# A change to a kernel

A Trainium2 kernel in raw Bass. Each change is traced through the code before it is run; then its result is given, and at the end why.

## The inputs

From the reference program:

~~~python
D_MODEL = 1024
BATCH = 1
SEQ = 1024
DEPTH = 1
DEC_BATCH = 1
DEC_SEQ = 64
PAST_LEN = 512
CHUNK = 64
Q_BLOCK = 128
D_LRU = 1024
N_LRU_HEADS = 8
LRU_HEAD = D_LRU // N_LRU_HEADS
CONV_W = 4
LRU_C = 8.0
N_HEADS = 8
N_KV_HEADS = 2
HEAD_DIM = 128
GROUP = N_HEADS // N_KV_HEADS
D_ATT = N_HEADS * HEAD_DIM
KV_DIM = N_KV_HEADS * HEAD_DIM
N_IDX_HEADS = 8
IDX_DIM = 64
TOPK_MAX = 256
D_MIX = D_LRU + D_ATT
IN_SPLITS = (D_LRU, D_LRU, D_ATT, KV_DIM, KV_DIM, D_ATT, N_IDX_HEADS * IDX_DIM, IDX_DIM, N_IDX_HEADS)
IN_OFFSETS = (1024, 2048, 3072, 3328, 3584, 4608, 5120, 5184)
D_IN = 5192
EPS = 1e-6
kernel_name = "hybrid_rglru_dsa_stream_step"
_drawn_inputs = setup_inputs
def setup_inputs(seed: int = 0) -> dict:
    key = jax.random.key(seed)
    ks = jax.random.split(key, 24)
    f32 = jnp.float32
    nrm = lambda k, s, sc: jax.random.normal(k, s, f32) * sc
    u = jax.random.uniform(ks[20], (DEPTH, D_LRU), f32, 0.9, 0.999)
    p = u ** (1.0 / LRU_C)
    lru_lambda = jnp.log(p) - jnp.log1p(-p)
    return {
        "x_prompt": nrm(ks[0], (BATCH, SEQ, D_MODEL), 1.0),
        "x_sample": nrm(ks[1], (DEC_BATCH, DEC_SEQ, D_MODEL), 1.0),
        "c_prompt": nrm(ks[2], (BATCH, D_MODEL), 1.0),
        "c_sample": nrm(ks[3], (DEC_BATCH, D_MODEL), 1.0),
        "cache_k": nrm(ks[4], (DEPTH, DEC_BATCH, PAST_LEN, N_KV_HEADS, HEAD_DIM), 1.0),
        "cache_v": nrm(ks[5], (DEPTH, DEC_BATCH, PAST_LEN, N_KV_HEADS, HEAD_DIM), 1.0),
        "cache_idx_k": nrm(ks[6], (DEPTH, DEC_BATCH, PAST_LEN, IDX_DIM), 1.0),
        "state_lru_h": nrm(ks[7], (DEPTH, DEC_BATCH, D_LRU), 0.5),
        "state_conv": nrm(ks[8], (DEPTH, DEC_BATCH, CONV_W - 1, D_LRU), 1.0),
        "w_mod": nrm(ks[9], (DEPTH, D_MODEL, 3 * D_MODEL), 0.5 * D_MODEL ** -0.5),
        "b_mod": nrm(ks[10], (DEPTH, 3 * D_MODEL), 0.02),
        "g_norm": 1.0 + nrm(ks[11], (DEPTH, D_MODEL), 0.02),
        "w_in": nrm(ks[12], (DEPTH, D_MODEL, D_IN), D_MODEL ** -0.5),
        "conv_w": nrm(ks[13], (DEPTH, CONV_W, D_LRU), CONV_W ** -0.5),
        "conv_b": nrm(ks[14], (DEPTH, D_LRU), 0.02),
        "w_r": nrm(ks[15], (DEPTH, N_LRU_HEADS, LRU_HEAD, LRU_HEAD), LRU_HEAD ** -0.5),
        "b_r": nrm(ks[16], (DEPTH, N_LRU_HEADS, LRU_HEAD), 0.02),
        "w_i": nrm(ks[17], (DEPTH, N_LRU_HEADS, LRU_HEAD, LRU_HEAD), LRU_HEAD ** -0.5),
        "b_i": nrm(ks[18], (DEPTH, N_LRU_HEADS, LRU_HEAD), 0.02),
        "lru_lambda": lru_lambda,
        "g_a": 1.0 + nrm(ks[19], (DEPTH, D_LRU), 0.02),
        "g_b": 1.0 + nrm(ks[21], (DEPTH, D_ATT), 0.02),
        "w_out": nrm(ks[22], (DEPTH, D_MIX, D_MODEL), D_MIX ** -0.5),
        "g_final": 1.0 + nrm(ks[23], (D_MODEL,), 0.02),
    }
def setup_inputs(seed=0):
    import zlib
    import numpy as np
    out = dict(_drawn_inputs(seed))
    spreads = {}
    factors = {'g_norm': 2.771, 'b_r': 8.0, 'b_i': 7.042, 'g_a': 8.0, 'g_b': 8.0, 'g_final': 2.902}
    for name, (base, spread) in spreads.items():
        noise = np.random.default_rng([zlib.crc32(name.encode()), seed]).standard_normal(out[name].shape)
        drawn = base * np.exp(spread * noise) if base else spread * noise
        out[name] = __import__('jax').numpy.asarray(drawn.astype(out[name].dtype))
    for name, factor in factors.items():
        out[name] = (out[name] * factor).astype(out[name].dtype)
    return out
~~~

## The kernel

This version passes the check below. Parts that the changes do not touch are left out, as marked.

~~~python
import concourse.bass as bass
import concourse.mybir as mybir
import numpy as np
from concourse.alu_op_type import AluOpType as ALU
F32 = mybir.dt.float32
F32R = mybir.dt.float32r
BF16 = mybir.dt.bfloat16
ACT = mybir.ActivationFunctionType
AX = mybir.AxisListType
P = 128
D = 1024
KT = D // P
# ... lines 13 to 15 left out
TP = S0 + T_SAMPLE
NCH = 3
CH = TP // NCH
CHUNK = 64
PAST = 512
NKEY = T_PROMPT + PAST + T_SAMPLE
NH, NKV, GROUP = 8, 2, 4
# ... lines 23 to 25 left out
NEG = -3.4028234663852886e38
TAKEN = -3.0e38
BIAS = -1.0e30
SM_SCALE = P ** -0.5
IW_SCALE = (NH * IDX) ** -0.5
NT = 9
ROUND_ONE_TILES = (7, 6, 5, 4, 3, 2)
# ... lines 33 to 35 left out
J_IQ, J_Q, J_K, J_V, J_LRU, J_ZB, J_END = 1, 5, 13, 15, 17, 33, 41
S_LRU, S_ZB = 17, 49
SETS_PER_STEP = 4
def tile_at(i):
    return (i * P, P) if i < NT - 1 else (S0, T_SAMPLE)
def keys_of(i):
    return (0, P * (i + 1)) if i < NT - 1 else (T_PROMPT, PAST + T_SAMPLE)
def pieces_of(i):
    n = keys_of(i)[1]
    if n <= 512:
        return [(0, n)]
    return [(0, n // 2), (n // 2, n - n // 2)]
def score_at(i):
    if i == NT - 1:
        return sum(P * (t + 1) for t in range(2, 8))
    return sum(P * (t + 1) for t in range(2, i))
def bias_at(i):
    return sum(P * (t + 1) for t in range(min(i, NT - 1)))
# ... lines 54 to 60 stand in the diff
    k0, n = keys_of(i)
    return [(k0 + P * t, min(P, n - P * t)) for t in range((n + P - 1) // P)]
OUT_ORDER = [(0, 0), (1, 0), (2, 0), (3, 0), (0, 1), (1, 1)]
# ... lines 64 to 69 stand in the diff
def attention_order():
    steps = [("head", u) for u in range(GROUP)] + [("turn", 0)]
# ... lines 72 to 74 left out
        for _ in range(min(n, INSIDE * KT - fills)):
# ... lines 76 to 80 left out
    for a, (i, g) in enumerate(PASSES):
        kts = len(key_tiles(i))
        more = a + 1 < len(PASSES)
        heads = [("head", u) for u in range(GROUP * (a + 1), GROUP * (a + 2))] if more else []
        at_once = -(-GROUP // max(1, kts - 3))
        for t in range(kts):
# ... lines 87 to 100 left out
            heads = heads[at_once:]
# ... lines 102 to 108 left out
MOD_CH = 2 * D // MOD_CHUNKS
EARLY_TILES = (0, 1, 2, 3)
# ... lines 111 to 120 stand in the diff
        return nc.alloc_semaphore(name)
    base = (nc.sbuf_base + 31) // 32 * 32
    def at(name, shape, dt, off):
# ... lines 124 to 132 left out
        def take(self, name, shape, dt):
            t = at(name, shape, dt, self.end)
            self.end += nbytes(shape, dt)
            assert self.end <= nc.sbuf_usable_end, (name, self.end)
            return t
    keep = Zone(base)
# ... lines 139 to 148 left out
    soft = keep.take("soft", [P, 4, KT], F32)
    ssq = keep.take("ssq", [P, 3, NT], F32)
    norm_v = keep.take("norm_v", [P, NT], F32)
    norm_q = keep.take("norm_q", [P, NT], F32)
# ... lines 153 to 158 stand in the diff
    lasts_t = keep.take("lasts_t", [64, P], F32)
    hsq = keep.take("hsq", [P, TP], F32)
    zone_scores = keep.end
    scores = keep.take("scores", [P, SCORES], F32)
    zone_h = keep.end
    zh = Zone(zone_h)
    h_hi = zh.take("h_hi", [P, KT, TP], F32R)
    h_lo = zh.take("h_lo", [P, KT, TP], F32R)
# ... lines 167 to 174 left out
    w_hi = zw.take("w_hi", [P, 2, KT, P], F32R)
    w_lo = zw.take("w_lo", [P, 2, KT, P], F32R)
    zone_s = zw.end
    zs = Zone(zone_s)
    stage = zs.take("stage", [P, 2, TP], F32)
# ... lines 180 to 187 left out
    ik_lo = z.take("ik_lo", [P, NKEY], F32R)
# ... lines 189 to 194 stand in the diff
    conv_hi = z.take("conv_hi", [P, TP], F32R)
# ... lines 196 to 200 left out
    mult = z.take("mult", [P, TP], F32)
# ... lines 202 to 210 left out
    k_hi = zx.take("k_hi", [P, NKV, NKEY], F32R)
    k_lo = zx.take("k_lo", [P, NKV, NKEY], F32R)
# ... lines 213 to 216 left out
    k_raw = z.take("k_raw", [P, NKV, NKEY], F32)
# ... lines 218 to 221 left out
    q_raw = z.take("q_raw", [P, NH, P], F32)
    pt_lo = z.take("pt_lo", [P, 2, 512], F32R)
    q_hi = z.take("q_hi", [P, NH, P], F32R)
    q_lo = z.take("q_lo", [P, NH, P], F32R)
    diag_b = z.take("diag_b", [P, 4, P], F32)
    zone_bias = z.end
    bias = z.take("bias", [P, BIASES], BF16)
# ... lines 229 to 233 left out
    probs_a = z.take("probs_a", [P, 4, D], F32)
    diag_a = z.take("diag_a", [P, 4, P], F32)
    probs_c = at("probs_c", [P, 8, 2 * P], F32, zone_scores)
    probs_b = at("probs_b", [P, 4, D], F32, zone_wsplit)
    z = Zone(zone_h)
    woa_hi = z.take("woa_hi", [P, KT, D], F32R)
# ... lines 240 to 246 stand in the diff
    wob_lo = z.take("wob_lo", [P, KT, D], F32R)
# ... lines 248 to 258 left out
    ps = nc.alloc_psum_tensor("ps", [P, 8, 512], F32)
# ... lines 260 to 266 left out
    def f32(ap):
        return ap.bitcast(F32)
# ... lines 269 to 279 left out
    w_lo_done = sem("w_lo_done")
    set_ready = sem("set_ready")
    set_read = sem("set_read")
# ... lines 283 to 309 left out
    iq_done = sem("iq_done")
    iw_done = sem("iw_done")
    ik_out = sem("ik_out")
# ... lines 313 to 318 stand in the diff
    kv_t = sem("kv_t")
# ... lines 320 to 349 left out
    ck_t = sem("ck_t")
# ... lines 351 to 356 stand in the diff
    bias_done = sem("bias_done")
    q_in = [sem(f"q_in{i}") for i in range(2)]
    q_hi_done = sem("q_hi_done")
    q_lo_done = sem("q_lo_done")
    zb_in = [sem(f"zb_in{i}") for i in range(2)]
    qk_ready = sem("qk_ready")
    logits = sem("logits")
    max_neg = sem("max_neg")
    exp_done = sem("exp_done")
# ... lines 366 to 378 left out
    wo_in = [sem(f"wo_in{i}") for i in range(2)]
    wo_hi_done = sem("wo_hi_done")
# ... lines 381 to 397 left out
    def split3(k, w_part_hi, w_part_lo, x_hi, x_lo, out, first, last):
        nc.tensor.matmul(out, w_part_hi, x_hi, start=first, stop=False)
        nc.tensor.matmul(out, w_part_hi, x_lo, start=False, stop=False)
        return nc.tensor.matmul(out, w_part_lo, x_hi, start=False, stop=last)
    block = nc.Block()
    with block:
        @block.sync
        def _(sp):
# ... lines 406 to 477 left out
                    sp.dma_start(kv_dst[m - 1][1], kv_rows[0:T_SAMPLE, (m - 1) % 2, 8, :]).then_inc(kv_out[(m - 1) % 2], 16)
# ... lines 479 to 485 stand in the diff
            sp.dma_start(kv_dst[3][0], kv_rows[:, 1, 0:8, :]).then_inc(kv_out[1], 16)
# ... lines 487 to 548 left out
            def load_wo(k):
                if k < 2:
                    sp.wait_ge(w_lo_done, J_END)
                elif k < KT + 2:
                    sp.wait_ge(wo_lo_done, k - 1)
                else:
                    sp.wait_ge(wob_lo_done, k - KT - 1)
                sp.dma_start(wo_raw[:, k % 2, :], w_out[k]).then_inc(wo_in[k % 2], 16)
            def load_q(p_):
                i, g = PASSES[p_]
# ... lines 559 to 564 stand in the diff
                    sp.wait_ge(q_lo_done, p_ - 1)
                heads = slice(GROUP * g, GROUP * (g + 1))
                sp.dma_start(q_raw[:, heads, 0:rows_],
                             q_s[heads, :, t0:t0 + rows_].rearrange("h p t -> p h t")).then_inc(q_in[g], 16)
            def load_zb(p_):
# ... lines 570 to 576 left out
                heads = slice(GROUP * g, GROUP * (g + 1))
# ... lines 578 to 593 left out
            for p_, (i, g) in enumerate(PASSES):
# ... lines 595 to 602 stand in the diff
                if p_ + 2 < len(PASSES):
# ... lines 604 to 649 left out
        def _(pool):
# ... lines 651 to 657 left out
            def split_w(j, slot, width=P):
                pool.wait_ge(w_hi_done, j + 1)
                pool.tensor_tensor(w_lo[:, slot, :, 0:width], w_raw[:, slot, :, 0:width],
                                   f32(w_hi[:, slot, :, 0:width]), ALU.subtract).then_inc(w_lo_done, 1)
            split_w(0, 0, 72)
            split_w(1, 1)
            for k in POOL_LOW:
                pool.wait_ge(h_hi_done, k + 1)
# ... lines 666 to 672 stand in the diff
                split_w(j, j % 2)
            def split_gates(i):
                pool.wait_ge(gw_hi_done, i + 1)
                pool.tensor_tensor(gw_lo[:, :, :], gw_raw[:, :, :], f32(gw_hi[:, :, :]), ALU.subtract).then_inc(gw_lo_done, 1)
# ... lines 677 to 699 left out
            def scale_zb(m):
                slot = (J_ZB + m) % 2
# ... lines 702 to 707 stand in the diff
            square_hidden(7)
            for m in range(1, KT):
# ... lines 710 to 712 left out
                if m == 3:
                    pool.wait_ge(v_hi_done, 2)
                    pool.tensor_tensor(v_lo[:, 0:12, :], v_raw[:, 0:12, :], f32(v_hi[:, 0:12, :]),
                                       ALU.subtract).then_inc(v_lo_done, 1)
                    pool.tensor_tensor(v_lo[0:T_SAMPLE, 12, :], v_raw[0:T_SAMPLE, 12, :],
# ... lines 718 to 737 stand in the diff
                if kind == "head":
# ... lines 739 to 747 stand in the diff
                elif kind == "out":
                    t0, r = tile_at(PASSES[n][0])
                    pool.wait_ge(o_sq_done, n + 1)
                    pool.tensor_tensor(o_sq[:, 0:2 * r], o_sq[:, 0:2 * r], o_sq[:, 2 * r:4 * r], ALU.add).then_inc(osum, 1)
# ... lines 752 to 758 left out
        def _(act):
# ... lines 760 to 769 left out
            def root(n, rows_=P, cols=slice(0, NT)):
                act.wait_ge(rs_step, 6 * n + 1)
                nc.scalar.activation(norm_q[0:rows_, cols], norm_v[0:rows_, cols], ACT.Sqrt).then_inc(rs_sqrt, 1)
# ... lines 773 to 793 left out
            def split_w(slot, loads, s_before=None, width=P):
                act.wait_ge(w_landed[slot], loads * 16)
                if s_before is not None:
                    act.wait_ge(set_ready, s_before)
                nc.scalar.activation(w_hi[:, slot, :, 0:width], w_raw[:, slot, :, 0:width], ACT.Copy).then_inc(w_hi_done, 1)
# ... lines 799 to 803 left out
            def read_set(s, dst, func, m=P, bias=None):
                for c in range(NCH):
                    act.wait_ge(set_ready, s * 3 + (c + 1))
                    b = 3 * (read_set.parity) + c
                    d = dst[0:m, CH * c:CH * (c + 1)]
                    if bias is None:
                        x = nc.scalar.activation(d, ps[0:m, b, 0:CH], func)
                    else:
                        x = nc.scalar.activation(d, ps[0:m, b, 0:CH], func, bias=bias)
                    x.then_inc(set_read, 1)
                read_set.parity = 1 - read_set.parity
# ... lines 815 to 823 left out
            for m in range(4):
# ... lines 825 to 827 left out
                if m >= 2:
                    act.wait_ge(iq_done, 4 * (m - 1))
                read_set(j, stage[:, j % 2, :], ACT.Copy)
                split_w(j % 2, (j + 2) // 2 + 1, 3 * j + 3)
            for u, (i, h, p_) in enumerate(INDEX_UNITS):
# ... lines 833 to 858 stand in the diff
                nc.scalar.activation(kv_rows[:, slot, 0:4, :], ps[:, 6, :].rearrange("p (t w) -> p t w", w=P),
                                     ACT.Copy).then_inc(kv_read, 1)
# ... lines 861 to 936 left out
            def read_zb(m, s):
                slot = (J_ZB + m) % 2
                act.wait_ge(staged[slot], 16 * (m // 2) + 80)
                read_set(s, stage[:, slot, :], ACT.Silu)
# ... lines 941 to 948 stand in the diff
                if m == 3:
                    act.wait_ge(v_in, 48)
                    nc.scalar.activation(v_hi[:, 0:12, :], v_raw[:, 0:12, :], ACT.Copy).then_inc(v_hi_done, 1)
                    nc.scalar.activation(v_hi[0:T_SAMPLE, 12, :], v_raw[0:T_SAMPLE, 12, :], ACT.Copy).then_inc(v_hi_done, 1)
                if m == 5:
# ... lines 954 to 957 left out
                    nc.scalar.activation(lasts_t[:, :], ps[0:64, 7, 0:P], ACT.Copy).then_inc(lasts_read, 1)
                    act.wait_ge(k_in, 64)
                    for g in range(NKV):
                        act.wait_ge(ck_t, g + 1)
# ... lines 962 to 979 stand in the diff
                if e >= 2:
                    act.wait_ge(proj_ready, e - 1)
# ... lines 982 to 1005 stand in the diff
                elif kind == "turn":
# ... lines 1007 to 1057 left out
        def _(pe):
# ... lines 1059 to 1098 left out
            def project(j, s, slot, width=P, first=False):
                pe.wait_ge(w_lo_done, j + 1)
                for c in range(NCH):
                    if not first:
                        pe.wait_ge(set_read, s * 3 + (c + 1 - 6))
                    out = ps[0:width, 3 * project.parity + c, 0:CH]
                    for k in range(KT):
                        cols = slice(CH * c, CH * (c + 1))
                        x = split3(k, w_hi[:, slot, k, 0:width], w_lo[:, slot, k, 0:width],
                                   h_hi[:, k, cols], h_lo[:, k, cols], out, k == 0, k == KT - 1)
                    x.then_inc(set_ready, 1)
                project.parity = 1 - project.parity
# ... lines 1111 to 1147 left out
            for u, (i, h, p_) in enumerate(INDEX_UNITS):
                t0, rows_ = tile_at(i)
                off, n = pieces_of(i)[p_]
                k0 = keys_of(i)[0] + off
                if u >= 2:
                    pe.wait_ge(relu_done, u - 1)
                out = ps[0:rows_, 6 + u % 2, 0:n]
# ... lines 1155 to 1161 stand in the diff
                slot = (J_K + m) % 2
                pe.wait_ge(set_read, 3 * (J_K + m) + 3)
# ... lines 1164 to 1220 left out
            for g in range(NKV):
                pe.wait_ge(ssa_read if g == 0 else lasts_read, 2 if g == 0 else 1)
                for t in range(4):
# ... lines 1224 to 1231 stand in the diff
                wh, wl = (woa_hi, woa_lo) if half == 0 else (wob_hi, wob_lo)
                b = 2 if e < INSIDE else 2 * ((e - INSIDE) % 4)
                for q in range(2):
                    cols = slice(512 * q, 512 * (q + 1))
# ... lines 1236 to 1238 left out
            def probs_of(u):
                if u >= GROUP * SMALL_PASS:
                    return probs_c[:, u % 8, :]
# ... lines 1242 to 1266 stand in the diff
                    rows_, kr = tile_at(i)[1], key_tiles(i)[t][1]
# ... lines 1268 to 1276 left out
                elif kind == "mix":
                    p_, t = TURNS[n]
                    i, g = PASSES[p_]
                    rows_ = tile_at(i)[1]
# ... lines 1281 to 1286 stand in the diff
                    kt, cols = key // P, slice(P * g, P * (g + 1))
                    split3(0, v_hi[0:kr, kt, cols], v_lo[0:kr, kt, cols], pt_hi[0:kr, n % 2, 0:GROUP * rows_],
# ... lines 1289 to 1340 left out
        def _(dve):
# ... lines 1342 to 1435 left out
            for m in range(4):
                j = J_IQ + m
                src = stage[:, j % 2, :]
                dve.wait_ge(set_read, 3 * j + 3)
                V.tensor_copy(iq_parts[lower, 2 * m, :], src[lower]).then_inc(iq_done, 1)
                V.tensor_copy(iq_parts[upper, 2 * m + 1, :], src[upper]).then_inc(iq_done, 1)
                dve.wait_ge(iq_done, 4 * m + 2)
                V.tensor_tensor(iq_parts[upper, 2 * m, :], src[lower], f32(iq_parts[lower, 2 * m, :]),
# ... lines 1444 to 1466 stand in the diff
                         best[0:tile_at(i)[1], min(i, 8) - 2, :]) for i in tiles}
                dve.wait_ge(select, before)
                V.memset(held, 0.0)
                for i in tiles:
                    V.max(w[i][1], w[i][0]).then_inc(select, 1)
                dve.wait_ge(select, before + len(tiles))
# ... lines 1473 to 1484 stand in the diff
            def col(v, i):
# ... lines 1486 to 1494 left out
            def lru_step(i, last):
# ... lines 1496 to 1516 left out
                done = 2 * len(EARLY)
                for tiles in LATE:
# ... lines 1519 to 1524 stand in the diff
            n_select += PER_STEP * KT
# ... lines 1526 to 1540 stand in the diff
            dve.wait_ge(kv_out[1], 64)
            dve.wait_ge(ya_out, 129)
            dve.wait_ge(select, n_select)
# ... lines 1544 to 1546 left out
            for i in (0, 1):
                end = bias_at(i) + P * (i + 1)
# ... lines 1549 to 1554 left out
            def probs_of(u):
                if u >= GROUP * SMALL_PASS:
                    return probs_c[:, u % 8, :]
                return probs_a[:, u % 8, :] if u % 8 < 4 else probs_b[:, u % 8 - 4, :]
# ... lines 1559 to 1578 left out
            for kind, n in attention_order():
                if kind == "head":
                    p_ = n // GROUP
                    i, g = PASSES[p_]
                    rows_, keys = tile_at(i)[1], keys_of(i)[1]
                    dve.wait_ge(qk_ready, n + 1)
# ... lines 1585 to 1591 stand in the diff
                    dve.wait_ge(logits, n + 1)
                    V.tensor_scalar(small[0:rows_, 1, c:c + 1], small[0:rows_, 0, c:c + 1], -SM_SCALE, None,
                                    ALU.mult).then_inc(max_neg, 1)
# ... lines 1595 to 1643 left out
            for t in range(NT):
# ... lines 1645 to 1657 left out
                V.tensor_tensor(y, w, x_res[r, t % 2, :], ALU.add).then_inc(out_step, 1)
                dve.wait_ge(fin_sq, t + 1)
                inv_rms(4 + t, ssq[:, 0, :], rstd[:, 0, :], rows_, slice(t, t + 1))
                V.scalar_tensor_tensor(y, y, rstd[r, 0, t:t + 1], gf_rows[r, :], ALU.mult, ALU.mult).then_inc(fin_done, 1)
# ... lines 1662 to 1667 stand in the diff
        "state_conv", "w_mod", "b_mod", "g_norm", "w_in", "conv_w", "conv_b", "w_r", "b_r", "w_i", "b_i",
# ... lines 1669 to 1688 left out
~~~

## The check

Each version is built for the chip and then run in the instruction-level simulator with its race detector on. The run must end, and the outputs must be finite and agree with the reference within bounds. A version can fail by a data race, a semaphore race, a deadlock, NaN or inf, wrong values, a read of memory that it has not written, or a refusal by the build. The simulator fills memory that was never written with NaN and refuses most reads of bytes that still belong to an earlier tile.

## Change 1, to the kernel above

~~~diff
--- before.py
+++ after.py
@@ -54,7 +54,22 @@
 SCORES = score_at(NT - 1) + PAST + T_SAMPLE
 BIASES = bias_at(NT - 1) + PAST + T_SAMPLE
 INDEX_TILES = (7, 6, 5, 4, 3, 2, 8)
-INDEX_UNITS = [(i, h, p) for i in INDEX_TILES for h in range(NH) for p in range(len(pieces_of(i)))]
+POOL_TILES = (3, 8)
+def index_units():
+    parts = [[(i, h, p) for i in INDEX_TILES if (i in POOL_TILES) == pool for h in range(NH)
+              for p in range(len(pieces_of(i)))] for pool in (False, True)]
+    spread = [((n + 0.5) / len(part), unit) for part in parts for n, unit in enumerate(part)]
+    return [unit for _, unit in sorted(spread)]
+INDEX_UNITS = index_units()
+def units_before(u):
+    pool = INDEX_UNITS[u][0] in POOL_TILES
+    return sum((i in POOL_TILES) == pool for i, _, _ in INDEX_UNITS[:u])
+POOL_UNITS = sum(i in POOL_TILES for i, _, _ in INDEX_UNITS)
+DVE_UNITS = len(INDEX_UNITS) - POOL_UNITS
+Q_INSIDE = 2
+Q_STEPS = [(b, c, k) for b in range(Q_INSIDE) for c in range(NCH) for k in range(KT)]
+def q_step_after(u):
+    return Q_STEPS[u // 2] if u % 2 and u // 2 < len(Q_STEPS) else None
 PASSES = [(i, g) for i in (2, 8, 3, 4, 5, 6, 7, 1, 0) for g in range(NKV)]
 SMALL_PASS = PASSES.index((1, 0))
 def key_tiles(i):
@@ -64,6 +79,7 @@
 for _t in range(4, NT):
     OUT_ORDER += [(_t, 0), (_t - 2, 1)]
 OUT_ORDER += [(NT - 2, 1), (NT - 1, 1)]
+WO_PASS = 4
 INSIDE = 2
 FILL_AFTER = {SMALL_PASS: 1, SMALL_PASS + 1: 2, SMALL_PASS + 2: 2, SMALL_PASS + 3: 4}
 FILL_BEFORE = {SMALL_PASS + 1: 1, SMALL_PASS + 2: 3}
@@ -111,10 +127,14 @@
 LATE_TILES = (4, 5, 6, 7, 8)
 POOL_LOW = (2, 5)
 SHARED_ROUNDS = TOPK_S // 8
-Q_ROUNDS = 14
+Q_ROUNDS = 12
 TOPK_ROUNDS = TOPK_P // 8
+FIRST_TILES = (7, 6)
+FIRST_ROUNDS = (7, 7, 7, 6, 6, 6)
+FIRST_SELECTION = 1 + max(units_before(u) for u, (i, _, _) in enumerate(INDEX_UNITS) if i in FIRST_TILES)
+BEFORE_LRU = (ROUND_ONE_TILES, (5, 4, 3, 2))
 EARLY = (5, 4, 3, 2)
-LATE = ((7, 6), (7, 6))
+LATE = ((7, 6), (7, 6, 3, 2))
 PER_STEP = 2 * (len(EARLY) + sum(len(tiles) for tiles in LATE))
 def build(nc, a):
     def sem(name):
@@ -153,6 +173,7 @@
     norm_t = keep.take("norm_t", [P, NT], F32)
     rstd = keep.take("rstd", [P, 3, NT], F32)
     iw = keep.take("iw", [P, NT, NH], F32)
+    small = keep.take("small", [P, 4, 8], F32)
     best = keep.take("best", [P, 7, 8], F32)
     held = soft[:, 0, 0:1]
     lasts = keep.take("lasts", [P, 8, 8], F32)
@@ -189,6 +210,7 @@
     relu = z.take("relu", [P, 3, 512], F32)
     ikw_rows = z.take("ikw_rows", [P, NT, 72], F32)
     cache_ik = z.take("cache_ik", [P, 4, IDX], F32)
+    relu_pool = z.take("relu_pool", [P, 2, 512], F32)
     z = Zone(zone_x)
     padded = z.take("padded", [P, TP + 4], F32)
     conv = z.take("conv", [P, TP], F32)
@@ -240,7 +262,6 @@
     woa_lo = z.take("woa_lo", [P, KT, D], F32R)
     zone_pt = z.end
     pt_hi = z.take("pt_hi", [P, 2, 512], F32R)
-    small = z.take("small", [P, 4, 8], F32)
     wo_raw = at("wo_raw", [P, 2, D], F32, zone_w)
     z = Zone(zone_x)
     wob_hi = z.take("wob_hi", [P, KT, D], F32R)
@@ -313,6 +334,7 @@
     index_ready = sem("index_ready")
     relu_done = sem("relu_done")
     index_added = sem("index_added")
+    pool_added = sem("pool_added")
     masked = sem("masked")
     select = sem("select")
     staged = [sem(f"staged_out{i}") for i in range(2)]
@@ -351,6 +373,7 @@
     ck_read = sem("ck_read")
     k_hi_done = sem("k_hi_done")
     k_lo_done = sem("k_lo_done")
+    k_lo_dve = sem("k_lo_dve")
     v_in = sem("v_in")
     v_hi_done = sem("v_hi_done")
     v_lo_done = sem("v_lo_done")
@@ -479,7 +502,8 @@
             def load_gates(i):
                 sp.dma_start(gw_raw[:, 0, :], a["w_r"][0, bass.ds(i, 1)].rearrange("h i j -> (h i) j")).then_inc(gw_in, 16)
                 sp.dma_start(gw_raw[:, 1, :], a["w_i"][0, bass.ds(i, 1)].rearrange("h i j -> (h i) j")).then_inc(gw_in, 16)
-            sp.wait_ge(index_added, len(INDEX_UNITS))
+            sp.wait_ge(index_added, DVE_UNITS)
+            sp.wait_ge(pool_added, 2 * POOL_UNITS)
             sp.wait_ge(ik_out, 32)
             load_gates(0)
             sp.wait_ge(kv_read, 12)
@@ -559,6 +583,7 @@
                 t0, rows_ = tile_at(i)
                 if p_ == 0:
                     sp.wait_ge(k_lo_done, 1)
+                    sp.wait_ge(k_lo_dve, 1)
                     for s in range(2):
                         sp.wait_ge(staged[s], 16 * 4)
                 if p_ >= 2:
@@ -595,8 +620,8 @@
                 t0, rows_ = tile_at(i)
                 if p_ + 2 < len(PASSES):
                     load_q(p_ + 2)
-                if p_ + 2 < KT + 2:
-                    load_wo(p_ + 2)
+                if 0 <= p_ - WO_PASS < KT:
+                    load_wo(p_ - WO_PASS + 2)
                 sp.wait_ge(yb_done, p_ + 1)
                 sp.dma_start(y_s[1, GROUP * g:GROUP * (g + 1), :, t0:t0 + rows_].rearrange("h p t -> p h t"),
                              y_b[:, 0:GROUP * rows_].rearrange("p (h t) -> p h t", h=GROUP)).then_inc(yb_out, 16)
@@ -666,7 +691,27 @@
                 pool.tensor_tensor(h_lo[:, k, :], x_t[:, k, :], f32(h_hi[:, k, :]), ALU.subtract).then_inc(h_lo_pool, 1)
             for j in range(2, J_Q + 2):
                 split_w(j, j % 2)
-            with pool.Fori(0, 4) as i:
+            pool.wait_ge(iw_done, 2)
+            for u, (i, h, p_) in enumerate(INDEX_UNITS):
+                if u == len(Q_STEPS) + 4:
+                    split_w(J_Q + 2, J_Q % 2)
+                if i not in POOL_TILES:
+                    continue
+                rows_ = tile_at(i)[1]
+                off, n = pieces_of(i)[p_]
+                v = units_before(u)
+                out = scores[0:rows_, score_at(i) + off:score_at(i) + off + n]
+                r = relu_pool[0:rows_, v % 2, 0:n]
+                weights = iw[0:rows_, i, h:h + 1].broadcast_to([rows_, n])
+                pool.wait_ge(relu_done, u + 1)
+                if h == 0:
+                    pool.tensor_tensor(out, r, weights, ALU.mult).then_inc(pool_added, 2)
+                else:
+                    pool.tensor_tensor(r, r, weights, ALU.mult).then_inc(pool_added, 1)
+                    pool.wait_ge(pool_added, 2 * v + 1)
+                    pool.tensor_tensor(out, out, r, ALU.add).then_inc(pool_added, 1)
+            split_w(J_Q + 3, (J_Q + 1) % 2)
+            with pool.Fori(1, 4) as i:
                 for u in range(2):
                     split_w(i * 2 + (J_Q + 2 + u), (J_Q + u) % 2)
             for j in range(J_K + 2, J_LRU + 2):
@@ -702,6 +747,13 @@
                 pool.wait_ge(set_read, 3 * (S_ZB + m) + 3 if m else 3 * (S_ZB - 2) + 3)
                 pool.tensor_tensor(stage[:, slot, :], stage[:, slot, :],
                                    vec[:, V_GB + m:V_GB + m + 1].broadcast_to([P, TP]), ALU.mult).then_inc(zb_scaled, 1)
+            def split_q(p_):
+                i, g = PASSES[p_]
+                rows_ = tile_at(i)[1]
+                heads = slice(GROUP * g, GROUP * (g + 1))
+                pool.wait_ge(q_hi_done, p_ + 1)
+                pool.tensor_tensor(q_lo[:, heads, 0:rows_], q_raw[:, heads, 0:rows_], f32(q_hi[:, heads, 0:rows_]),
+                                   ALU.subtract).then_inc(q_lo_done, 1)
             gate_conv(7)
             scale_zb(0)
             split_w(J_ZB + 3, (J_ZB + 3) % 2)
@@ -718,20 +770,14 @@
                                        f32(v_hi[0:T_SAMPLE, 12, :]), ALU.subtract).then_inc(v_lo_done, 1)
                 if m == 5:
                     pool.wait_ge(k_hi_done, 1)
-                    pool.tensor_tensor(k_lo[:, :, :], k_raw[:, :, :], f32(k_hi[:, :, :]), ALU.subtract).then_inc(k_lo_done, 1)
-            def split_q(p_):
-                i, g = PASSES[p_]
-                rows_ = tile_at(i)[1]
-                heads = slice(GROUP * g, GROUP * (g + 1))
-                pool.wait_ge(q_hi_done, p_ + 1)
-                pool.tensor_tensor(q_lo[:, heads, 0:rows_], q_raw[:, heads, 0:rows_], f32(q_hi[:, heads, 0:rows_]),
-                                   ALU.subtract).then_inc(q_lo_done, 1)
+                    pool.tensor_tensor(k_lo[:, 0, :], k_raw[:, 0, :], f32(k_hi[:, 0, :]), ALU.subtract).then_inc(k_lo_done, 1)
+                if m == 6:
+                    split_q(0)
             def split_y(e):
                 rows_ = tile_at(OUT_ORDER[e][0])[1]
                 pool.wait_ge(y_hi_done, e + 1)
                 pool.tensor_tensor(y_lo[:, e % 2, :, 0:rows_], y_raw[:, e % 2, :, 0:rows_],
                                    f32(y_hi[:, e % 2, :, 0:rows_]), ALU.subtract).then_inc(y_lo_done, 1)
-            split_q(0)
             pool.wait_ge(ssa_ready, 1)
             pool.memset(hsq[:, :], 0.0).then_inc(osum, 1)
             for kind, n in attention_order():
@@ -739,9 +785,10 @@
                     p_ = n // GROUP
                     if n % GROUP == GROUP - 1 and p_ + 1 < len(PASSES):
                         split_q(p_ + 1)
-                    if n % GROUP == GROUP - 1 and p_ < KT:
-                        pool.wait_ge(wo_hi_done, p_ + 1)
-                        pool.tensor_tensor(woa_lo[:, p_, :], wo_raw[:, p_ % 2, :], f32(woa_hi[:, p_, :]),
+                    k = p_ - WO_PASS
+                    if n % GROUP == GROUP - 1 and 0 <= k < KT:
+                        pool.wait_ge(wo_hi_done, k + 1)
+                        pool.tensor_tensor(woa_lo[:, k, :], wo_raw[:, k % 2, :], f32(woa_hi[:, k, :]),
                                            ALU.subtract).then_inc(wo_lo_done, 1)
                 elif kind == "prep":
                     split_y(n)
@@ -833,26 +880,38 @@
                 rows_ = tile_at(i)[1]
                 n = pieces_of(i)[p_][1]
                 act.wait_ge(index_ready, u + 1)
-                if u >= 3:
-                    act.wait_ge(index_added, u - 2)
-                nc.scalar.activation(relu[0:rows_, u % 3, 0:n], ps[0:rows_, 6 + u % 2, 0:n], ACT.Relu).then_inc(relu_done, 1)
-            act.wait_ge(iq_done, 16)
-            def read_q(i, u):
-                slot = (J_Q + u) % 2
-                if not isinstance(i, int):
-                    act.wait_ge(staged[slot], i * 16)
-                read_set(i * 2 + (J_Q + u), stage[:, slot, :], ACT.Copy)
-                split_w(slot, i + ((J_Q + 2 + u) // 2 + 1), i * 6 + (3 * (J_Q + u) + 3))
-            for u in range(2):
-                read_q(0, u)
+                v = units_before(u)
+                if i in POOL_TILES:
+                    dst = relu_pool[0:rows_, v % 2, 0:n]
+                    if v >= 2:
+                        act.wait_ge(pool_added, 2 * (v - 1))
+                else:
+                    dst = relu[0:rows_, v % 3, 0:n]
+                    if v >= 3:
+                        act.wait_ge(index_added, v - 2)
+                nc.scalar.activation(dst, ps[0:rows_, 6 + u % 2, 0:n], ACT.Relu).then_inc(relu_done, 1)
+                b, c, k = q_step_after(u) or (0, 0, 0)
+                if k == KT - 1:
+                    j = J_Q + b
+                    act.wait_ge(set_ready, 3 * j + c + 1)
+                    act.wait_ge(iq_done, 16)
+                    nc.scalar.activation(stage[:, j % 2, CH * c:CH * (c + 1)], ps[:, 3 * (j % 2) + c, 0:CH],
+                                         ACT.Copy).then_inc(set_read, 1)
+                    if c == NCH - 1:
+                        split_w(j % 2, (j + 2) // 2 + 1, 3 * j + 3)
+            read_set.parity = J_Q % 2
             with act.Fori(1, 4) as i:
                 for u in range(2):
-                    read_q(i, u)
+                    slot = (J_Q + u) % 2
+                    act.wait_ge(staged[slot], i * 16)
+                    read_set(i * 2 + (J_Q + u), stage[:, slot, :], ACT.Copy)
+                    split_w(slot, i + ((J_Q + 2 + u) // 2 + 1), i * 6 + (3 * (J_Q + u) + 3))
             def read_rows(m):
                 slot = m % 2
                 if m == 0:
                     act.wait_ge(ik_out, 32)
-                    act.wait_ge(index_added, len(INDEX_UNITS))
+                    act.wait_ge(index_added, DVE_UNITS)
+                    act.wait_ge(pool_added, 2 * POOL_UNITS)
                 if m >= 2:
                     act.wait_ge(kv_out[slot], 32)
                 act.wait_ge(kv_t, 3 * m + 1)
@@ -941,8 +1000,34 @@
             with act.Fori(0, 7) as i:
                 lru_step(i, False)
             lru_step(7, True)
+            def split_q(p_):
+                i, g = PASSES[p_]
+                rows_ = tile_at(i)[1]
+                heads = slice(GROUP * g, GROUP * (g + 1))
+                act.wait_ge(q_in[g], 16 * (p_ // 2 + 1))
+                if p_ >= 2:
+                    act.wait_ge(qk_ready, GROUP * (p_ - 1))
+                nc.scalar.activation(q_hi[:, heads, 0:rows_], q_raw[:, heads, 0:rows_], ACT.Copy).then_inc(q_hi_done, 1)
+            def probs_of(u):
+                if u >= GROUP * SMALL_PASS:
+                    return probs_c[:, u % 8, :]
+                return probs_a[:, u % 8, :] if u % 8 < 4 else probs_b[:, u % 8 - 4, :]
+            def exponentials(n):
+                i, g = PASSES[n // GROUP]
+                rows_, keys = tile_at(i)[1], keys_of(i)[1]
+                w = probs_of(n)[0:rows_, 0:keys]
+                act.wait_ge(max_neg, n + 1)
+                nc.scalar.activation(w, w, ACT.Exp, bias=small[0:rows_, 1, n % 8:n % 8 + 1], scale=SM_SCALE,
+                                     accum_out=small[0:rows_, 2, n % 8:n % 8 + 1]).then_inc(exp_done, 1)
+                p_ = n // GROUP
+                if n % GROUP == GROUP - 1 and p_ + 1 < len(PASSES):
+                    split_q(p_ + 1)
+                k = p_ - WO_PASS
+                if n % GROUP == GROUP - 1 and 0 <= k < KT:
+                    act.wait_ge(wo_in[k % 2], 16 * (k // 2 + 1))
+                    nc.scalar.activation(woa_hi[:, k, :], wo_raw[:, k % 2, :], ACT.Copy).then_inc(wo_hi_done, 1)
             read_set.parity = (S_ZB + 1) % 2
-            for m in range(1, KT):
+            for m in range(1, KT - 1):
                 if J_ZB + 2 + m < J_END:
                     split_w((J_ZB + m) % 2, (J_ZB + 2 + m) // 2 + 1, 3 * (S_ZB + m) + 3)
                 read_zb(m, S_ZB + m)
@@ -962,18 +1047,18 @@
                         nc.scalar.activation(k_raw[:, g, T_PROMPT:T_PROMPT + PAST], ps[:, 6 + g, :], ACT.Copy).then_inc(ck_read, 1)
                     act.wait_ge(ck_read, 2)
                     nc.scalar.activation(k_hi[:, :, :], k_raw[:, :, :], ACT.Copy).then_inc(k_hi_done, 1)
-            def split_q(p_):
-                i, g = PASSES[p_]
-                rows_ = tile_at(i)[1]
-                heads = slice(GROUP * g, GROUP * (g + 1))
-                act.wait_ge(q_in[g], 16 * (p_ // 2 + 1))
-                if p_ >= 2:
-                    act.wait_ge(qk_ready, GROUP * (p_ - 1))
-                nc.scalar.activation(q_hi[:, heads, 0:rows_], q_raw[:, heads, 0:rows_], ACT.Copy).then_inc(q_hi_done, 1)
-            def probs_of(u):
-                if u >= GROUP * SMALL_PASS:
-                    return probs_c[:, u % 8, :]
-                return probs_a[:, u % 8, :] if u % 8 < 4 else probs_b[:, u % 8 - 4, :]
+                if m == 6:
+                    split_q(0)
+                    root(2)
+            slot = (J_ZB + 7) % 2
+            act.wait_ge(staged[slot], 16 * 3 + 80)
+            for c in range(NCH):
+                if c == NCH - 1:
+                    for n in range(GROUP):
+                        exponentials(n)
+                act.wait_ge(set_ready, 3 * (S_ZB + 7) + c + 1)
+                nc.scalar.activation(stage[:, slot, CH * c:CH * (c + 1)], ps[:, 3 * ((S_ZB + 7) % 2) + c, 0:CH],
+                                     ACT.Silu).then_inc(set_read, 1)
             def split_y(e):
                 rows_ = tile_at(OUT_ORDER[e][0])[1]
                 act.wait_ge(y_in[e % 2], 16 * (e // 2 + 1))
@@ -982,24 +1067,9 @@
                 else:
                     act.wait_ge(turned, TURNS_UPTO[SMALL_PASS - 1])
                 nc.scalar.activation(y_hi[:, e % 2, :, 0:rows_], y_raw[:, e % 2, :, 0:rows_], ACT.Copy).then_inc(y_hi_done, 1)
-            split_q(0)
-            root(2)
-            def exponentials(n):
-                i, g = PASSES[n // GROUP]
-                rows_, keys = tile_at(i)[1], keys_of(i)[1]
-                w = probs_of(n)[0:rows_, 0:keys]
-                act.wait_ge(max_neg, n + 1)
-                nc.scalar.activation(w, w, ACT.Exp, bias=small[0:rows_, 1, n % 8:n % 8 + 1], scale=SM_SCALE,
-                                     accum_out=small[0:rows_, 2, n % 8:n % 8 + 1]).then_inc(exp_done, 1)
-                p_ = n // GROUP
-                if n % GROUP == GROUP - 1 and p_ + 1 < len(PASSES):
-                    split_q(p_ + 1)
-                if n % GROUP == GROUP - 1 and p_ < KT:
-                    act.wait_ge(wo_in[p_ % 2], 16 * (p_ // 2 + 1))
-                    nc.scalar.activation(woa_hi[:, p_, :], wo_raw[:, p_ % 2, :], ACT.Copy).then_inc(wo_hi_done, 1)
             due = []
             for kind, n in attention_order():
-                if kind == "head":
+                if kind == "head" and n >= GROUP:
                     for u in due:
                         exponentials(u)
                     due = [n]
@@ -1155,7 +1225,18 @@
                 nc.tensor.matmul(out, iq_parts[:, h, t0:t0 + rows_], ik_hi[:, k0:k0 + n], start=True, stop=False)
                 nc.tensor.matmul(out, iq_parts[:, h, t0:t0 + rows_], ik_lo[:, k0:k0 + n], start=False,
                                  stop=True).then_inc(index_ready, 1)
-            with pe.Fori(0, 4) as i:
+                if q_step_after(u):
+                    b, c, k = q_step_after(u)
+                    j, cols = J_Q + b, slice(CH * c, CH * (c + 1))
+                    if k == 0:
+                        pe.wait_ge(w_lo_done, j + 1)
+                        pe.wait_ge(set_read, 3 * j + c + 1 - 6)
+                    x = split3(k, w_hi[:, j % 2, k, :], w_lo[:, j % 2, k, :], h_hi[:, k, cols], h_lo[:, k, cols],
+                               ps[:, 3 * (j % 2) + c, 0:CH], k == 0, k == KT - 1)
+                    if k == KT - 1:
+                        x.then_inc(set_ready, 1)
+            project.parity = J_Q % 2
+            with pe.Fori(1, 4) as i:
                 for u in range(2):
                     project(i * 2 + (J_Q + u), i * 2 + (J_Q + u), (J_Q + u) % 2)
             def turn_rows(m):
@@ -1224,8 +1305,6 @@
                     x = nc.tensor.transpose(ps[:, 6 + g, P * t:P * (t + 1)], cache_k_rows[:, t, P * g:P * (g + 1)], ident[:, :])
                 x.then_inc(ck_t, 1)
             project(J_ZB + 6, S_ZB + 6, (J_ZB + 6) % 2)
-            project(J_ZB + 7, S_ZB + 7, (J_ZB + 7) % 2)
-            pe.wait_ge(ck_read, 2)
             def out_step_of(e, k):
                 t, half = OUT_ORDER[e]
                 rows_ = tile_at(t)[1]
@@ -1242,25 +1321,43 @@
                 return probs_a[:, u % 8, :] if u % 8 < 4 else probs_b[:, u % 8 - 4, :]
             def diag_of(u):
                 return diag_a[:, u % 8, :] if u % 8 < 4 else diag_b[:, u % 8 - 4, :]
-            pe.wait_ge(k_lo_done, 1)
+            def logits_of(n):
+                p_ = n // GROUP
+                i, g = PASSES[p_]
+                rows_ = tile_at(i)[1]
+                k0, keys = keys_of(i)
+                h = n % 8
+                if n % GROUP == 0:
+                    pe.wait_ge(q_lo_done, p_ + 1)
+                if n >= 2:
+                    pe.wait_ge(logits, n - 1)
+                for q in range((keys + 511) // 512):
+                    off, w = 512 * q, min(512, keys - 512 * q)
+                    cols = slice(k0 + off, k0 + off + w)
+                    x = split3(0, q_hi[:, h, 0:rows_], q_lo[:, h, 0:rows_], k_hi[:, g, cols], k_lo[:, g, cols],
+                               ps[0:rows_, logits_bank(n) + q, 0:w], True, True)
+                x.then_inc(qk_ready, 1)
+            pe.wait_ge(w_lo_done, J_ZB + 8)
+            for c in range(NCH):
+                pe.wait_ge(set_read, 3 * (S_ZB + 7) + c + 1 - 6)
+                cols = slice(CH * c, CH * (c + 1))
+                slot = (J_ZB + 7) % 2
+                for k in range(KT):
+                    x = split3(k, w_hi[:, slot, k, :], w_lo[:, slot, k, :], h_hi[:, k, cols], h_lo[:, k, cols],
+                               ps[:, 3 * ((S_ZB + 7) % 2) + c, 0:CH], k == 0, k == KT - 1)
+                x.then_inc(set_ready, 1)
+                if c == 0:
+                    pe.wait_ge(ck_read, 2)
+                    pe.wait_ge(k_lo_done, 1)
+                    pe.wait_ge(k_lo_dve, 1)
+                if c < 2:
+                    logits_of(2 * c)
+                    logits_of(2 * c + 1)
             pe.wait_ge(set_read, 3 * (S_ZB + 7) + 3)
             for kind, n in attention_order():
                 if kind == "head":
-                    p_ = n // GROUP
-                    i, g = PASSES[p_]
-                    rows_ = tile_at(i)[1]
-                    k0, keys = keys_of(i)
-                    h = n % 8
-                    if n % GROUP == 0:
-                        pe.wait_ge(q_lo_done, p_ + 1)
-                    if n >= 2:
-                        pe.wait_ge(logits, n - 1)
-                    for q in range((keys + 511) // 512):
-                        off, w = 512 * q, min(512, keys - 512 * q)
-                        cols = slice(k0 + off, k0 + off + w)
-                        x = split3(0, q_hi[:, h, 0:rows_], q_lo[:, h, 0:rows_], k_hi[:, g, cols], k_lo[:, g, cols],
-                                   ps[0:rows_, logits_bank(n) + q, 0:w], True, True)
-                    x.then_inc(qk_ready, 1)
+                    if n >= GROUP:
+                        logits_of(n)
                 elif kind == "turn":
                     p_, t = TURNS[n]
                     i = PASSES[p_][0]
@@ -1281,6 +1378,7 @@
                     key, kr = key_tiles(i)[t]
                     if n == 0:
                         pe.wait_ge(v_lo_done, 2)
+                        pe.wait_ge(logits, GROUP)
                     if t == 0 and p_ >= 2:
                         pe.wait_ge(yb_done, p_ - 1)
                     pe.wait_ge(pt_lo_done, n + 1)
@@ -1444,23 +1542,47 @@
                                 ALU.subtract).then_inc(iq_done, 1)
                 V.tensor_tensor(iq_parts[lower, 2 * m + 1, :], src[upper], f32(iq_parts[upper, 2 * m + 1, :]),
                                 ALU.subtract).then_inc(iq_done, 1)
+            def mask(i):
+                end = score_at(i) + P * (i + 1)
+                V.memset(scores[0:CHUNK, end - CHUNK:end], NEG).then_inc(masked, 1)
+            V.memset(soft[:, 3, 0:1], 0.0).then_inc(select, 1)
             dve.wait_ge(iw_done, 2)
             for u, (i, h, p_) in enumerate(INDEX_UNITS):
                 rows_ = tile_at(i)[1]
                 off, n = pieces_of(i)[p_]
                 out = scores[0:rows_, score_at(i) + off:score_at(i) + off + n]
+                if i in POOL_TILES:
+                    continue
+                v = units_before(u)
                 dve.wait_ge(relu_done, u + 1)
                 if h == 0:
-                    x = V.tensor_scalar(out, relu[0:rows_, u % 3, 0:n], iw[0:rows_, i, h:h + 1], None, ALU.mult)
+                    x = V.tensor_scalar(out, relu[0:rows_, v % 3, 0:n], iw[0:rows_, i, h:h + 1], None, ALU.mult)
                 else:
-                    dve.wait_ge(index_added, u - len(pieces_of(i)) + 1)
-                    x = V.scalar_tensor_tensor(out, relu[0:rows_, u % 3, 0:n], iw[0:rows_, i, h:h + 1], out,
+                    dve.wait_ge(index_added, v - len(pieces_of(i)) + 1)
+                    x = V.scalar_tensor_tensor(out, relu[0:rows_, v % 3, 0:n], iw[0:rows_, i, h:h + 1], out,
                                                ALU.mult, ALU.add)
                 x.then_inc(index_added, 1)
-            dve.wait_ge(index_added, len(INDEX_UNITS))
+                v += 1 - FIRST_SELECTION
+                if v == 0:
+                    dve.wait_ge(index_added, FIRST_SELECTION)
+                    for tile in FIRST_TILES:
+                        mask(tile)
+                    dve.wait_ge(masked, len(FIRST_TILES))
+                if v > 0 and v % 3 == 0 and v // 3 <= 2 * len(FIRST_ROUNDS):
+                    step = v // 3 - 1
+                    tile = FIRST_ROUNDS[step // 2]
+                    w = scores[:, score_at(tile):score_at(tile) + keys_of(tile)[1]]
+                    b = best[:, tile - 2, :]
+                    dve.wait_ge(select, step + 1)
+                    if step % 2 == 0:
+                        V.max(b, w).then_inc(select, 1)
+                    else:
+                        V.match_replace(w, b, w, TAKEN).then_inc(select, 1)
+            dve.wait_ge(index_added, DVE_UNITS)
+            dve.wait_ge(pool_added, 2 * POOL_UNITS)
             for i in ROUND_ONE_TILES:
-                end = score_at(i) + P * (i + 1)
-                V.memset(scores[0:CHUNK, end - CHUNK:end], NEG).then_inc(masked, 1)
+                if i not in FIRST_TILES:
+                    mask(i)
             dve.wait_ge(masked, len(ROUND_ONE_TILES))
             def select_round(tiles, before):
                 w = {i: (scores[0:tile_at(i)[1], score_at(i):score_at(i) + keys_of(i)[1]],
@@ -1473,12 +1595,10 @@
                 V.memset(held, 0.0)
                 for i in tiles:
                     V.match_replace(w[i][0], w[i][1], w[i][0], TAKEN).then_inc(select, 1)
-            V.memset(soft[:, 3, 0:1], 0.0).then_inc(select, 1)
+            n_select = 1 + 2 * len(FIRST_ROUNDS)
             with dve.Fori(0, Q_ROUNDS) as i:
-                select_round(INDEX_TILES, i * 14 + 1)
-            with dve.Fori(0, SHARED_ROUNDS - Q_ROUNDS) as i:
-                select_round((8,), i * 2 + (14 * Q_ROUNDS + 1))
-            n_select = 1 + 14 * Q_ROUNDS + 2 * (SHARED_ROUNDS - Q_ROUNDS)
+                select_round(INDEX_TILES, i * 14 + n_select)
+            n_select += 14 * Q_ROUNDS
             V.memset(padded[:, 0:3], 0.0).then_inc(taps, 1)
             V.memset(soft[:, 1, 0:1], 0.0).then_inc(lru, 1)
             V.memset(soft[:, 2, 0:1], 0.0).then_inc(ya_out, 1)
@@ -1519,6 +1639,9 @@
                     select_round(tiles, i * PER_STEP + (n_select + done))
                     done += 2 * len(tiles)
             other_taps(0)
+            for tiles in BEFORE_LRU:
+                select_round(tiles, n_select)
+                n_select += 2 * len(tiles)
             with dve.Fori(0, 7) as i:
                 lru_step(i, False)
             lru_step(7, True)
@@ -1526,15 +1649,21 @@
             dve.wait_ge(gate_ready, KT)
             V.tensor_tensor(gate_cols[:, :, :], ps[:, 7, 0:16].rearrange("p (m b) -> p m b", b=2),
                             vec[:, V_GATE:V_GATE + 8].unsqueeze(2).broadcast_to([P, 8, 2]), ALU.add).then_inc(gate_read, 1)
-            left = {i: TOPK_ROUNDS - Q_ROUNDS - KT * sum(i in tiles for tiles in (EARLY, *LATE)) for i in ROUND_ONE_TILES}
-            few = min(left.values())
-            with dve.Fori(0, few) as i:
-                select_round(ROUND_ONE_TILES, i * 12 + n_select)
-            n_select += 12 * few
-            others = tuple(i for i in ROUND_ONE_TILES if left[i] > few)
-            with dve.Fori(0, max(left.values()) - few) as i:
-                select_round(others, i * (2 * len(others)) + n_select)
-            n_select += 2 * len(others) * (max(left.values()) - few)
+            with dve.Fori(0, SHARED_ROUNDS - Q_ROUNDS) as i:
+                select_round((8,), i * 2 + n_select)
+            n_select += 2 * (SHARED_ROUNDS - Q_ROUNDS)
+            left = {i: TOPK_ROUNDS - Q_ROUNDS - FIRST_ROUNDS.count(i) - sum(i in tiles for tiles in BEFORE_LRU)
+                    - KT * sum(i in tiles for tiles in (EARLY, *LATE)) for i in ROUND_ONE_TILES}
+            while any(left.values()):
+                tiles = tuple(i for i in ROUND_ONE_TILES if left[i])
+                rounds = min(left[i] for i in tiles)
+                with dve.Fori(0, rounds) as i:
+                    select_round(tiles, i * (2 * len(tiles)) + n_select)
+                n_select += 2 * len(tiles) * rounds
+                for i in tiles:
+                    left[i] -= rounds
+            dve.wait_ge(k_hi_done, 1)
+            V.tensor_tensor(k_lo[:, 1, :], k_raw[:, 1, :], f32(k_hi[:, 1, :]), ALU.subtract).then_inc(k_lo_dve, 1)
             dve.wait_ge(ssa_read, 2)
             inv_rms(2, ssq[:, 1, :], rstd[:, 1, :])
             dve.wait_ge(kv_out[0], 64)
@@ -1585,7 +1714,7 @@
                     if n >= 8:
                         dve.wait_ge(turned, TURNS_UPTO[p_ - 2])
                     b = logits_bank(n)
-                    src = ps[0:rows_, b:b + 2, :].rearrange("p b n -> p (b n)")[:, 0:keys]
+                    src = ps[0:rows_, b:b + (keys + 511) // 512, :].rearrange("p b n -> p (b n)")[:, 0:keys]
                     c = n % 8
                     V.tensor_tensor_reduce(probs_of(n)[0:rows_, 0:keys], src, bias[0:rows_, bias_at(i):bias_at(i) + keys],
                                            1.0, NEG, ALU.add, ALU.max, small[0:rows_, 0, c:c + 1]).then_inc(logits, 1)
@@ -1662,6 +1791,8 @@
                 if t + 3 < NT:
                     scale_first(t + 3)
 def logits_bank(u):
+    if u < GROUP:
+        return 6 + u % 2
     return u % 2 if u >= GROUP * SMALL_PASS else 2 * (u % 2)
 TURNS_UPTO = [sum(len(key_tiles(i)) for i, _ in PASSES[:p + 1]) for p in range(len(PASSES))]
 _INS = ["x_prompt", "x_sample", "c_prompt", "c_sample", "cache_k", "cache_v", "cache_idx_k", "state_lru_h",
~~~

### Trace

1. Hunks in order.
 - Constants: `INDEX_UNITS` merges two streams, and `units_before`, `POOL_UNITS`, `DVE_UNITS`, `Q_STEPS` are new.
 - `WO_PASS = 4`, `Q_ROUNDS` 14 to 12, `FIRST_*`, `BEFORE_LRU`, `LATE`.
 - SBUF: `small` moves from the h zone to `keep`, and `relu_pool` (4096 bytes) is new.
 - Semaphores: `pool_added`, `k_lo_dve`.
 - SP: waits split, `load_wo` shifted by four passes.
 - Pool: score units for tiles 3 and 8, half of `k_lo`, `split_q(0)` earlier.
 - ACT: relu into two buffers, sets 5 and 6 read among the units, `split_q(0)`, `root(2)` and exponentials 0 to 3 earlier.
 - PE: projections 5 and 6 in single k steps, and the last projection mixed with logits 0 to 3 in banks 6 and 7.
 - DVE: early rounds for tiles 7 and 6, rounds redistributed, `k_lo[:, 1]`.

2. Unit counts. Tiles 7, 6, 5 and 4 have two pieces (16 units each) and tile 2 has one (8), so `DVE_UNITS` is 72. Tile 3 has 8 and tile 8 (576 keys) has 16, so `POOL_UNITS` is 24. The total is 96. A near tie in the sort key may fall either way, but it is computed once and all engines read that list; the order inside each stream is kept.

3. Are the relu buffers safe? For a DVE unit, ACT waits `index_added` at v - 2, which is unit v - 3 finished, the last user of `v % 3`. For a Pool unit it waits `2 * (v - 1)`, units 0 to v - 2 finished, the last user of `v % 2`. First trips v = 0 and 1 wait for nothing; v = 2 waits 2; v = 23 waits 44. Each Pool unit adds 2: once by 2 at `h == 0`, otherwise 1 + 1.

4. Pool's read after write: `pool.wait_ge(pool_added, 2 * v + 1)` needs all 2v earlier increments plus the in-place multiply. It covers both `r` and the previous head's `out`. For tile 8 the previous head is unit v - 2, also covered. All operands are SBUF, so GpSimd may use them. The increment of 2 is unusual: the Trainium skill's overview says compute semaphores increment by 1. Nothing printed shows the builder refusing 2, so this stays a small risk.

5. Interleaved projections. Odd u from 1 to 95 gives 48 steps, exactly `Q_STEPS`. `(0, 0, 0)` is a non-empty tuple, so `if q_step_after(u)` takes the first step. Set 5 uses banks 3 to 5, set 6 banks 0 to 2, index units 6 and 7. PE waits `set_read` 10, 11, 12, then 13, 14, 15: sets 3 and 4. The start flag clears only its own bank, so index matmuls between k steps leave the partial sums alone.

6. ACT side: k = 7 for set 5 falls at u = 15, 31, 47, waiting `set_ready` 16, 17, 18. Then `split_w(1, 4, 18)` has the values of the old `read_q(0, 0)`. Set 6 ends at u = 95 with `split_w(0, 5, 21)`. Stage slots are free by `iq_done` 16. Both parities are set to 1, right for set 7.

7. Could Pool and ACT lock? Pool at u = 52 runs `split_w(7, 1)`, waiting `w_hi_done` 8, which ACT posts at u = 47. ACT up to there needs only Pool units below 48, which Pool handles before 52. Split 8 follows the loop, and `Fori(1, 4)` covers 9 to 14. No cycle.

8. Early selection. `FIRST_SELECTION` is 32. After v = 31 the shifted v is 0, tiles 7 and 6 are masked, `masked` 2. Shifted v = 3, 6, ..., 36 gives 12 steps; the largest is 40, so all run. Step 0 waits `select` 1 from the moved memset, step 11 waits 12, then the count is 13 = `1 + 2 * len(FIRST_ROUNDS)`. The other four masks bring `masked` to 6, after `pool_added` 48.

9. Rounds left. The old split gave tiles 7 and 6 14 + 16 rounds plus the remainder. `TOPK_P` is not printed; with the reference's 256 it gives 32 rounds. Tiles 7 and 6: 32 - 12 - 3 - 1 - 16 = 0. Tiles 5 and 4: 32 - 12 - 2 - 8 = 10. Tiles 3 and 2: 32 - 12 - 2 - 16 = 2. The `while` runs (5, 4, 3, 2) twice and (5, 4) eight times. `PER_STEP` is 2 * (4 + 2 + 4) = 20, matching `done`. Tile 8 keeps its total, later.

10. `relu_pool` bytes. Later users of the zone are gated: SP's gate load, ACT's `read_rows(0)` and DVE's `padded` memset all follow `pool_added` 48. The full zone sum cannot be formed from the printed lines; growth is 4 KiB in the index zone and 128 bytes in `keep`.

11. `k_lo`: Pool writes group 0, DVE group 1, both after `k_hi_done`. SP's load over the aliased area waits both semaphores, and so does PE before logits 0. DVE reaches its half without needing ACT past m = 5.

12. Does ACT at m = 6 lock? `split_q(0)` needs `q_in[0]`, from SP after both halves of `k_lo`; those come from Pool m = 5 and DVE. `root(2)` needs DVE's `inv_rms(2)`, just after. The position of SP's `load_q(0)` and `load_q(1)` against the store of gate set 7 is in left-out lines. Were it after, ACT would wait for ever; no printed line shows that.

13. Last projection: set 56 uses banks 0 to 2. PE: c = 0, logits 0 and 1; c = 1, logits 2 and 3; c = 2. Logits 2 waits `logits` 1. ACT reads c = 0 and 1, runs exponentials 0 to 3, reads c = 2. Everything those need is issued by PE before c = 2. Pool made `q_lo_done` 1 at m = 6, before its wait for `set_read` 171.

14. Banks 6 and 7: `ck_read` 2 frees the cache transposes, and the gate columns in bank 7 were read by DVE before `k_lo_dve`. Tile 2 has 384 keys, one bank, and `src` now takes `b:b + 1`. The first mix waits `logits` 4, so the logits there have been read. Heads 4 and on use banks 0 to 3 after PE's `set_read` 171.

15. Do early exponentials overwrite live weights? `probs_b` aliases the split weights, but u = 0 to 3 take `probs_a`. `small` no longer lies past the h zone; it is in `keep`. Head 4 needs `qk_ready` 5, behind PE's last projection.

16. `load_wo`: passes 4 to 11 load 2 to 9 and consume 0 to 7, the old distance. At pass 4 SP waits `wo_lo_done` 1, which Pool posts at head 19, before `yb_done` 5. The woa parts are complete at pass 11, ahead of pass 14.

17. Weighing. No fault was found in printed lines. Remaining risks, in order: SP's hidden load order (deadlock), the increment of 2, and hidden space. The riskiest new access is PE's logits into banks 6 and 7 during the last projection, closed by `pe.wait_ge(ck_read, 2)`, `pe.wait_ge(k_lo_dve, 1)` and, for the first mix, `pe.wait_ge(logits, GROUP)`. The forecast is that the version should pass.

Verdict before the run: it passes the check (chance of passing: 77 in 100).

### Result

The version passed the check.

## Why change 1 passed

A near version failed with a data race:

~~~text
RaceCondition: Single-core race (core 0)
READ(h_lo_72) without proper synchronization with prior op WRITE(small_130) which is DVE instruction #834, but this READ is only synchronized with DVE instructions through #833.
Prior Instruction I-7846 : DVE TensorScalarPtr wait:S[logits]>=2 out=[dt.float32@small_130_set+9:[[32, 128], [1, 1]]] in=[dt.float32@small_130_set+1:[[32, 128], [1, 1]], -0.08838834764831845] op0=AluOpType.mult reverse0=False op1=AluOpType.bypass reverse1=False apply_transpose=False is_tensor_scalar_addr=False is_scalar_tensor_tensor=False is_tensor_tensor_scan=False negate_second_output=False  update:S[max_neg]++1
[cut]
~~~

From that version to this one:

~~~diff
--- before.py
+++ after.py
@@ -174,4 +174,5 @@
     rstd = keep.take("rstd", [P, 3, NT], F32)
     iw = keep.take("iw", [P, NT, NH], F32)
+    small = keep.take("small", [P, 4, 8], F32)
     best = keep.take("best", [P, 7, 8], F32)
     held = soft[:, 0, 0:1]
@@ -262,5 +263,4 @@
     zone_pt = z.end
     pt_hi = z.take("pt_hi", [P, 2, 512], F32R)
-    small = z.take("small", [P, 4, 8], F32)
     wo_raw = at("wo_raw", [P, 2, D], F32, zone_w)
     z = Zone(zone_x)
~~~

The easiest place to break was the tiny buffer `small`. PE now issues `logits_of(2 * c)` and `logits_of(2 * c + 1)` between column chunks of the last projection, which still reads `h_lo[:, k, cols]`. DVE answers each head by writing `small`.

In the near version `small` followed `pt_hi` in `Zone(zone_h)`, bytes that `h_lo` also occupies. The message names `small_130` and `h_lo_72`. Its DVE write, waiting `S[logits]>=2` with output at `small_130_set+9`, is head 1's scaled negative maximum in row 1, column 1. The reader is likely a matmul of chunk `c == 2`: `logits_of(3)` waits `logits` 2, which covers DVE through #833 but not the next write, #834. Nothing orders that write with the read.

The line `small = keep.take("small", [P, 4, 8], F32)` in the keep zone removes the shared bytes. The rule comes from the message: an access to bytes another engine wrote must be synchronised with that write. In the kernel before the change, `project(J_ZB + 7, ...)` and PE's wait for `set_read` `3 * (S_ZB + 7) + 3` preceded every head, so `small` was written only after the last `h_lo` read. `pt_hi` can stay, because turns still follow that wait. On a chip the overlap could feed wrong values into the projection (not run).

The trace in hindsight. The forecast was right, but its reasons only partly meet the real risk. Step 15 noted that `small` is in `keep`, without asking whether early heads would write over live `h_lo`. Its words "no longer lies past the h zone" are false: it was taken from `Zone(zone_h)` and, by the message, shared bytes with `h_lo`. Step 17 ranked PE's logits in banks 6 and 7 as the riskiest new access; the near run points to DVE's writes to `small`. The pass settles, for build and simulator only, the doubts of step 4 (increment of 2), step 10 (space) and step 12 (left-out SP order). Step 9's 32 rounds rested on an unprinted `TOPK_P`.

To carry over. When work is moved ahead of the last read of a buffer, list every small buffer that the moved work writes on any engine, and check whether its zone overlays the bytes still being read.
